# Two-layer trunk: spatial gating, dilated attention, gated feed-forward, split-precision matmuls

A Trainium2 kernel in Tile, and a series of changes to it. Each change is traced through the code, then its result is given.

The kernel runs two layers over 256 rows. Each weight block of 512 columns is streamed by DMA in chunks of two K tiles, split by ScalarE and VectorE into high and low halves (`wh`, `wl`, four slots each), and multiplied into two PSUM tiles `Z`, three matmuls per K tile and row half. After a block its `done` generator becomes a job that reads `Z`, applies norms, rotary factors, gating or attention, and transposes the result into operands for later blocks. `Queues` models engine time: each K step adds 1284 ns to `q.pe`, and `run_jobs` resumes a job once its modelled time has passed and the backlog is small enough, so this model fixes the order in which instructions are issued. `Lease` objects limit how many `Z` pairs, temporaries, side banks and attention units are in flight, while the 30 "g" slots hold the operands without a lease.

## The inputs

The reference program's inputs, by name, type and shape:

~~~text
x: float32 [1, 256, 2048]
mix_norm: float32 [2, 2048]
w_in: float32 [2, 2048, 7168]
a_ln_g: float32 [2, 8, 128]
a_ln_b: float32 [2, 8, 128]
a_w_s: float32 [2, 8, 128, 128]
a_b_s: float32 [2, 8, 128]
q_norm: float32 [2, 128]
k_norm: float32 [2, 128]
a_out_norm: float32 [2, 1024]
b_out_norm: float32 [2, 1024]
w_out: float32 [2, 2048, 2048]
ffn_norm: float32 [2, 2048]
w_gate: float32 [2, 2048, 5632]
w_up: float32 [2, 2048, 5632]
w_down: float32 [2, 5632, 2048]
~~~

## The kernel

This version passes the check below.

~~~python
from contextlib import ExitStack
import concourse.bass as bass
import concourse.tile as tile
from concourse import mybir
from concourse._compat import with_exitstack
from concourse.masks import make_identity
F32 = mybir.dt.float32
F32R = mybir.dt.float32r
BF16 = mybir.dt.bfloat16
ACTF = mybir.ActivationFunctionType
ALU = mybir.AluOpType
P = 128
D = 2048
SEQ = 256
NT = SEQ // P
DEPTH = 2
KD = D // P
NG = 8
NH = 8
HH = 4
W = 512
D_FF = 5632
NFF = D_FF // W
KFF = D_FF // P
A_WIDTH = 1024
DIL = ((128, 1), (512, 4), (2048, 16))
NQ = len(DIL)
EPS = 1e-6
BIG = 1e30
KC = 2
RAW_BUFS = 5
W_BUFS = 4
SPLIT_AHEAD = 3
DMA_AHEAD = SPLIT_AHEAD + RAW_BUFS - 1
GEN_BUFS = 30
MM_NS = 214
MARGIN_NS = 250
BACKLOG_NS = 4000
UNIT_NS = 1500
UNITS = 3
DBG = True
class Queues:
    def __init__(self):
        self.pe = 0.0
        self.at = {"act": 0.0, "dve": 0.0, "pool": 0.0}
        self.chain = 0.0
    def spend(self, engine, ns):
        start = max(self.at[engine], self.chain, self.pe)
        self.at[engine] = start + ns
        self.chain = start + ns + 90
    def spend_pe(self, ns):
        self.pe = max(self.pe, self.chain) + ns
        self.chain = self.pe + 90
    def backlog(self):
        return max(self.at["act"], self.at["dve"]) - self.pe
class Engine:
    def __init__(self, queues, engine, name, cost):
        self._q, self._e, self._name, self._cost = queues, engine, name, cost
    def __getattr__(self, op):
        f = getattr(self._e, op)
        def call(**kw):
            n = 1
            for d in kw["out"].shape[1:]:
                n *= d
            self._q.spend(self._name, self._cost(op, n, kw))
            return f(**kw)
        return call
def act_cost(op, n, kw):
    return 90 + 0.84 * n + (0 if isinstance(kw.get("scale", 1.0), float) else 90)
def dve_cost(op, n, kw):
    if op == "bn_stats":
        n = 128
    return 70 + n * (0.52 if op == "tensor_scalar" else 1.05)
def pool_cost(op, n, kw):
    return 1000
class Lease:
    def __init__(self, q, n):
        self.q, self.free = q, [0.0] * n
    def can(self, n):
        return sum(f <= self.q.pe for f in self.free) >= n
    def take(self, n=1):
        if not self.can(n):
            yield lambda: self.can(n)
        self.free.sort()
        del self.free[:n]
    def give(self, n=1):
        self.free += [self.q.chain] * n
class Block:
    def __init__(self, src, kts, operand, done):
        self.src = src
        self.kts = kts
        self.operand = operand
        self.done = done
@with_exitstack
def trunk_kernel(ctx: ExitStack, tc: tile.TileContext, aps: dict):
    nc = tc.nc
    PSUM = bass.MemoryType.PSUM
    q = Queues()
    act = Engine(q, nc.scalar, "act", act_cost)
    dve = Engine(q, nc.vector, "dve", dve_cost)
    pool = Engine(q, nc.gpsimd, "pool", pool_cost)
    t2_lease = Lease(q, 5)
    sd_lease = Lease(q, 2)
    sc_lease = Lease(q, 1)
    unit_lease = Lease(q, UNITS)
    mm_lease = Lease(q, 2)
    const = ctx.enter_context(tc.tile_pool(name="const", bufs=1))
    gen = ctx.enter_context(tc.tile_pool(name="gen", bufs=GEN_BUFS))
    raw_p = ctx.enter_context(tc.tile_pool(name="raw_p", bufs=RAW_BUFS))
    w_p = ctx.enter_context(tc.tile_pool(name="w_p", bufs=W_BUFS))
    tmp = ctx.enter_context(tc.tile_pool(name="tmp", bufs=5))
    st_p = ctx.enter_context(tc.tile_pool(name="st_p", bufs=32))
    mm_p = ctx.enter_context(tc.tile_pool(name="mm_p", bufs=4, space=PSUM))
    sc_p = ctx.enter_context(tc.tile_pool(name="sc_p", bufs=1, space=PSUM))
    sd_p = ctx.enter_context(tc.tile_pool(name="sd_p", bufs=2, space=PSUM))
    def slot(shape, dtype, name):
        return gen.tile(shape, dtype, tag="g", name=name)
    def t2(name, shape=(P, W), dtype=F32):
        return tmp.tile(list(shape), dtype, tag="t2", name=name)
    def stat(name, shape):
        return st_p.tile(list(shape), F32, tag="st", name=name)
    def side(name, shape=(P, 2, SEQ)):
        return sd_p.tile(list(shape), F32, tag="sd", name=name)
    ident = const.tile([P, P], F32, name="ident")
    mhalf = const.tile([P, 16], F32, name="mhalf")
    junk = const.tile([P, W], BF16, name="junk")
    masks = const.tile([P, NQ, P + SEQ], BF16, name="masks")
    cs = const.tile([P, 2, NT, P], F32, name="cs")
    mixg = const.tile([P, DEPTH, KD], F32, name="mixg")
    ffng = const.tile([P, DEPTH, KD], F32, name="ffng")
    aog = const.tile([P, DEPTH, NG], F32, name="aog")
    bog = const.tile([P, DEPTH, NH], F32, name="bog")
    bs = const.tile([P, DEPTH, NG], F32, name="bs")
    xs = [const.tile([P, D], F32, name=f"xs{t}") for t in range(NT)]
    def rsqrt(out, in_, scale, n):
        flat = 1
        for d in n:
            flat *= d
        s = stat("rsq", [P, *n])
        e = mhalf[:, :flat]
        if len(n) == 2:
            e = e.rearrange("p (a b) -> p a b", a=n[0])
        dve.tensor_scalar(out=s, in0=in_, scalar1=scale, scalar2=EPS, op0=ALU.mult, op1=ALU.add)
        pool.tensor_tensor(out=out, in0=s, in1=e, op=ALU.pow)
    def pause(ns):
        q.chain = max(q.chain, q.pe) + ns
        yield
    class Job:
        def __init__(self, steps, limit):
            self.steps = steps
            self.limit = limit
            self.t = q.pe
            self.when = None
        def step(self):
            saved, q.chain = q.chain, self.t
            try:
                self.when = next(self.steps)
            except StopIteration:
                jobs.remove(self)
            self.t, q.chain = q.chain, saved
    jobs = []
    def add(steps, limit=BACKLOG_NS):
        jobs.append(Job(steps, limit))
        jobs.sort(key=lambda job: -job.limit)
    def run_jobs(extra=0):
        for job in list(jobs):
            if job.t + MARGIN_NS <= q.pe and (job.when is None or job.when()):
                if q.backlog() <= job.limit + extra:
                    job.step()
    def drain(ready):
        stuck = 0
        while not ready():
            assert stuck < 2000, "operand is never made"
            stuck += 1
            q.pe += 100
            if DBG: print("drain", round(q.pe), q.at, len(jobs), [(round(j.t), j.steps.__name__, j.steps.gi_frame.f_lineno) for j in jobs][:3])
            run_jobs(1000)
    def split_scaled(hi, lo, src, g):
        act.activation(out=hi, in_=src, func=ACTF.Copy, scale=g)
        dve.scalar_tensor_tensor(
            out=lo, in0=src, scalar=g, in1=hi.bitcast(F32), op0=ALU.mult, op1=ALU.subtract)
    def transpose_pair(src_of, c0, name):
        tp = side(name)
        for i in range(2):
            for t in range(NT):
                q.spend_pe(108)
                nc.tensor.transpose(
                    out=tp[:, i, t * P:(t + 1) * P], in_=src_of(t)[:, (c0 + i) * P:(c0 + i + 1) * P],
                    identity=ident)
        return tp
    def quad_T(src_of, put, g_of, name):
        yield from sd_lease.take(2)
        hi = slot([P, 4, SEQ], F32R, name + "h")
        lo = slot([P, 4, SEQ], F32R, name + "l")
        tps = [transpose_pair(src_of, 2 * pr, name + "p") for pr in range(2)]
        yield
        for pr in range(2):
            tp = tps[pr]
            if g_of is None:
                sl = slice(2 * pr, 2 * pr + 2)
                act.activation(out=hi[:, sl, :], in_=tp, func=ACTF.Copy)
                dve.tensor_tensor(
                    out=lo[:, sl, :], in0=tp, in1=hi[:, sl, :].bitcast(F32), op=ALU.subtract)
            else:
                for i in range(2):
                    k = 2 * pr + i
                    split_scaled(hi[:, k, :], lo[:, k, :], tp[:, i, :], g_of(k))
            sd_lease.give()
            if pr == 0:
                yield
        put(hi, lo)
    class Layer:
        pass
    layers = [Layer() for _ in range(DEPTH)]
    for l, L in enumerate(layers):
        L.l = l
        L.xT = {}
        L.fT = {}
        L.aT = {}
        L.bT = {}
        L.hT = {}
        L.kv = {}
        L.s = {}
        L.tab_ready = False
    def operand(table):
        def get(kt, t):
            drain(lambda: kt // 4 in table)
            hi, lo = table[kt // 4]
            sl = slice(t * P, (t + 1) * P)
            return hi[:, kt % 4, sl], lo[:, kt % 4, sl]
        return get
    def row_scale(ssq, n, width, name):
        r = const.tile([P, NT], F32, name=name)
        s = stat("rs", [P, NT])
        dve.tensor_reduce(out=s, in_=ssq, axis=mybir.AxisListType.X, op=ALU.add)
        rsqrt(r, s, 1.0 / width, (NT,))
        return r
    def layer_consts(L):
        l = L.l
        yield from pause(9000)
        yield from t2_lease.take(2)
        L.tab = slot([P, 4, NT, P], F32, "tab")
        g = [t2("gn", (P, 2, P)) for _ in range(2)]
        for i, nm in enumerate(("k_norm", "q_norm")):
            nc.sync.dma_start(out=g[i], in_=aps[nm][l].partition_broadcast(P))
        yield from pause(6000)
        for i in range(2):
            for j in range(2):
                for t in range(NT):
                    dve.scalar_tensor_tensor(
                        out=L.tab[:, 2 * i + j, t, :], in0=cs[:, j, t, :],
                        scalar=1.0 if i == 0 else -(P ** -0.5), in1=g[i][:, j, :],
                        op0=ALU.mult, op1=ALU.mult)
            t2_lease.give()
            yield
        L.tab_ready = True
        yield from pause(9000)
        L.lng = slot([P, A_WIDTH], F32, "lng")
        L.lnb = slot([P, A_WIDTH], F32, "lnb")
        L.wsT = slot([P, NG, P], F32, "wsT")
        nc.sync.dma_start(out=L.lng, in_=aps["a_ln_g"][l].partition_broadcast(P))
        nc.sync.dma_start(out=L.lnb, in_=aps["a_ln_b"][l].partition_broadcast(P))
        nc.sync.dma_start(out=L.wsT, in_=aps["a_w_s"][l])
        yield from pause(9000)
        pool.affine_select(
            out=L.wsT, in_=L.wsT, pattern=[[0, NG], [1, P]], compare_op=ALU.is_ge, fill=0.0,
            base=0, channel_multiplier=-1)
    def qk_done(L, half, which):
        def job(Z):
            i = 0 if which == "k" else 1
            yield lambda: hasattr(L, "r")
            ssq = stat("qss", [P, NT, HH])
            for t in range(NT):
                for h in range(HH):
                    act.activation(
                        out=junk[:, :P], in_=Z[t][:, h * P:(h + 1) * P], func=ACTF.Square,
                        scale=L.r[:, t:t + 1], accum_out=ssq[:, t, h:h + 1])
                yield
            f = stat("qf", [P, NT, HH])
            rsqrt(f, ssq, 1.0 / P, (NT, HH))
            yield lambda: L.tab_ready
            yield from t2_lease.take(4)
            f2 = stat("qf2", [P, NT, HH])
            for t in range(NT):
                dve.tensor_scalar(
                    out=f2[:, t, :], in0=f[:, t, :], scalar1=L.r[:, t:t + 1], scalar2=None,
                    op0=ALU.mult)
            ro = []
            pns = []
            for t in range(NT):
                pn = t2("pn", (P, HH, P))
                dve.tensor_tensor(
                    out=pn, in0=Z[t].rearrange("p (h d) -> p h d", h=HH),
                    in1=f2[:, t, :].unsqueeze(2).to_broadcast([P, HH, P]), op=ALU.mult)
                pns.append(pn)
                yield
            mm_lease.give()
            for t in range(NT):
                pn = pns[t]
                o = t2("ro", (P, HH, P))
                A = L.tab[:, 2 * i, t, :]
                B = L.tab[:, 2 * i + 1, t, :]
                hf = P // 2
                for a, b in ((0, hf), (hf, 0)):
                    dve.tensor_tensor(
                        out=o[:, :, a:a + hf], in0=pn[:, :, b:b + hf],
                        in1=B[:, a:a + hf].unsqueeze(1).to_broadcast([P, HH, hf]), op=ALU.mult)
                yield
                dve.tensor_tensor(
                    out=pn, in0=pn, in1=A.unsqueeze(1).to_broadcast([P, HH, P]), op=ALU.mult)
                dve.tensor_tensor(out=o, in0=o, in1=pn, op=ALU.add)
                t2_lease.give()
                ro.append(o.rearrange("p h d -> p (h d)"))
                yield
            yield from sd_lease.take(2)
            dst = slot([P, HH, SEQ], F32, f"{which}T")
            tps = [transpose_pair(lambda t: ro[t], 2 * pr, "qkp") for pr in range(2)]
            t2_lease.give(2)
            yield
            for pr in range(2):
                act.activation(out=dst[:, 2 * pr:2 * pr + 2, :], in_=tps[pr], func=ACTF.Copy)
                sd_lease.give()
            L.kv[half, which] = dst
        return job
    def v_done(L, half):
        def job(Z):
            v = slot([P, NT, W], F32, "v")
            for t in range(NT):
                act.activation(out=v[:, t, :], in_=Z[t], func=ACTF.Copy, scale=L.r[:, t:t + 1])
            mm_lease.give()
            L.kv[half, "v"] = v
            b_out = slot([P, NT, W], F32, "b_out")
            L.kv[half, "b"] = b_out
            yield lambda: all((half, w) in L.kv for w in ("k", 0, 1, 2))
            units = [(h, t) for h in range(HH) for t in range(NT)]
            left = [len(units)]
            for h, t in units:
                yield from unit_lease.take()
                yield from sc_lease.take()
                add(attn_unit(L, half, h, t, left), UNIT_NS)
                yield
            yield lambda: not left[0]
            for t in range(NT):
                act.activation(
                    out=junk, in_=b_out[:, t, :], func=ACTF.Square,
                    accum_out=L.bss[:, t, half:half + 1])
            yield
            if half == 1:
                L.r_b = row_scale(L.bss, 2, 1024, f"rb{L.l}")
            yield from quad_T(
                lambda t: b_out[:, t, :], lambda hi, lo: L.bT.__setitem__(half, (hi, lo)),
                lambda k: bog[:, L.l, half * HH + k:half * HH + k + 1], "bT")
        return job
    def attn_unit(L, half, h, t, left):
        n = (t + 1) * P
        kT = L.kv[half, "k"]
        v = L.kv[half, "v"]
        s = slot([P, NQ + 1, n], F32, "s")
        p = slot([P, NQ + 1, n], F32, "p")
        ps = s[:, NQ, :]
        pT = p[:, NQ, :].rearrange("p (c k) -> p c k", k=P)
        sc = sc_p.tile([P, NQ, SEQ], F32, tag="sc", name="sc")
        for g in range(NQ):
            q.spend_pe(1.67 * n)
            nc.tensor.matmul(
                out=sc[:, g, :n], lhsT=L.kv[half, g][:, h, t * P:(t + 1) * P], rhs=kT[:, h, :n],
                start=True, stop=True)
        yield
        m = stat("m", [P, 1])
        moff = 0 if t == 0 else P
        dve.tensor_tensor_reduce(
            out=s[:, :NQ, :], in0=sc[:, :, :n], in1=masks[:, :, moff:moff + n], scale=1.0,
            scalar=3.0e38, op0=ALU.add, op1=ALU.min, accum_out=m)
        sc_lease.give()
        lsum = stat("l", [P, 1])
        act.activation(
            out=p[:, :NQ, :], in_=s[:, :NQ, :], func=ACTF.Exp, scale=-1.0, bias=m, accum_out=lsum)
        yield
        dve.tensor_tensor(out=ps, in0=p[:, 0, :], in1=p[:, 1, :], op=ALU.add)
        dve.tensor_tensor(out=ps, in0=ps, in1=p[:, 2, :], op=ALU.add)
        rl = stat("rl", [P, 1])
        dve.reciprocal(out=rl, in_=lsum)
        yield
        yield from sd_lease.take()
        tp = side("pT", (P, t + 1, P))
        for c in range(t + 1):
            q.spend_pe(108)
            nc.tensor.transpose(out=tp[:, c, :], in_=ps[:, c * P:(c + 1) * P], identity=ident)
        yield
        act.activation(out=pT, in_=tp, func=ACTF.Copy)
        sd_lease.give()
        yield
        yield from sd_lease.take()
        o = side("o", (P, P))
        for c in range(t + 1):
            q.spend_pe(214)
            nc.tensor.matmul(
                out=o, lhsT=pT[:, c, :], rhs=v[:, c, h * P:(h + 1) * P], start=c == 0, stop=c == t)
        yield
        act.activation(
            out=L.kv[half, "b"][:, t, h * P:(h + 1) * P], in_=o, func=ACTF.Copy, scale=rl)
        sd_lease.give()
        unit_lease.give()
        left[0] -= 1
    def gv_done(L, blk):
        def job(Z):
            yield from t2_lease.take(2)
            vh = slot([P, NT, HH, P], F32, "vh")
            vg = []
            for t in range(NT):
                a = t2("vg")
                act.activation(out=a, in_=Z[t], func=ACTF.Gelu, scale=L.r[:, t:t + 1])
                vg.append(a)
            mm_lease.give()
            yield
            mv = stat("mv", [P, NT, HH, 2])
            for t in range(NT):
                for g in range(HH):
                    bst = stat("bst", [P, 6])
                    dve.bn_stats(out=bst, in_=vg[t][:, g * P:(g + 1) * P])
                    dve.bn_aggr(out=mv[:, t, g, :], in_=bst)
                yield
            rstd = stat("rstd", [P, NT, HH])
            rsqrt(rstd, mv[:, :, :, 1], 1.0, (NT, HH))
            yield
            for t in range(NT):
                for g in range(HH):
                    dve.tensor_scalar(
                        out=vh[:, t, g, :], in0=vg[t][:, g * P:(g + 1) * P],
                        scalar1=mv[:, t, g, 0:1], scalar2=rstd[:, t, g:g + 1],
                        op0=ALU.subtract, op1=ALU.mult)
                t2_lease.give()
                yield
                flat = vh[:, t, :, :].rearrange("p h d -> p (h d)")
                sl = slice(blk * W, (blk + 1) * W)
                dve.tensor_tensor(out=flat, in0=flat, in1=L.lng[:, sl], op=ALU.mult)
                dve.tensor_tensor(out=flat, in0=flat, in1=L.lnb[:, sl], op=ALU.add)
                yield
            L.kv["vh", blk] = vh
        return job
    def gu_done(L, blk):
        def job(Z):
            ug = slot([P, NT, HH, P], F32, "ug")
            for t in range(NT):
                act.activation(
                    out=ug[:, t, :, :].rearrange("p h d -> p (h d)"), in_=Z[t], func=ACTF.Gelu,
                    scale=L.r[:, t:t + 1])
            mm_lease.give()
            yield lambda: ("vh", blk) in L.kv
            vh = L.kv["vh", blk]
            yield from sd_lease.take(2)
            ao = slot([P, NT, HH, P], F32, "ao")
            gts = [side("gt", (P, 2, NT, P)) for pr in range(2)]
            for g in range(HH):
                q.spend_pe(427)
                nc.tensor.matmul(
                    out=gts[g // 2][:, g % 2, :, :], lhsT=L.wsT[:, blk * HH + g, :],
                    rhs=vh[:, :, g, :], start=True, stop=True)
            yield
            for g in range(HH):
                dve.scalar_tensor_tensor(
                    out=ao[:, :, g, :], in0=gts[g // 2][:, g % 2, :, :],
                    scalar=bs[:, L.l, blk * HH + g:blk * HH + g + 1], in1=ug[:, :, g, :],
                    op0=ALU.add, op1=ALU.mult)
                if g % 2:
                    sd_lease.give()
            yield
            rows = [ao[:, t, :, :].rearrange("p h d -> p (h d)") for t in range(NT)]
            for t in range(NT):
                act.activation(
                    out=junk, in_=rows[t], func=ACTF.Square, accum_out=L.ass[:, t, blk:blk + 1])
            yield from quad_T(
                lambda t: rows[t], lambda hi, lo: L.aT.__setitem__(blk, (hi, lo)),
                lambda k: aog[:, L.l, blk * HH + k:blk * HH + k + 1], "aT")
            if blk == 1:
                L.r_a = row_scale(L.ass, 2, 1024, f"ra{L.l}")
        return job
    def x_columns(j, ssq, table, g_of, scale_done):
        cols = slice(j * W, (j + 1) * W)
        for t in range(NT):
            act.activation(
                out=junk, in_=xs[t][:, cols], func=ACTF.Square, accum_out=ssq[:, t, j:j + 1])
        yield from quad_T(
            lambda t: xs[t][:, cols], lambda hi, lo: table.__setitem__(j, (hi, lo)),
            lambda k: g_of(4 * j + k), "xT")
        if j == D // W - 1:
            scale_done()
    def wout_done(L, j, part):
        def job(Z):
            yield lambda: hasattr(L, "r_" + part)
            cols = slice(j * W, (j + 1) * W)
            r = L.r_a if part == "a" else L.r_b
            for t in range(NT):
                dve.scalar_tensor_tensor(
                    out=xs[t][:, cols], in0=Z[t], scalar=r[:, t:t + 1], in1=xs[t][:, cols],
                    op0=ALU.mult, op1=ALU.add)
            mm_lease.give()
            yield
            if part == "a":
                def scale_done():
                    L.r2 = row_scale(L.fss, 4, D, f"r2{L.l}")
                yield from x_columns(
                    j, L.fss, L.fT, lambda k: ffng[:, L.l, k:k + 1], scale_done)
        return job
    def gate_done(L, j):
        def job(Z):
            yield lambda: hasattr(L, "r2")
            yield from t2_lease.take(2)
            s = [t2("s") for t in range(NT)]
            for t in range(NT):
                act.activation(out=s[t], in_=Z[t], func=ACTF.Silu, scale=L.r2[:, t:t + 1])
            mm_lease.give()
            L.s[j] = s
        return job
    def up_done(L, j):
        def job(Z):
            s = L.s.pop(j)
            for t in range(NT):
                dve.scalar_tensor_tensor(
                    out=s[t], in0=Z[t], scalar=L.r2[:, t:t + 1], in1=s[t],
                    op0=ALU.mult, op1=ALU.mult)
            mm_lease.give()
            yield
            yield from quad_T(
                lambda t: s[t], lambda hi, lo: L.hT.__setitem__(j, (hi, lo)), None, "hT")
            t2_lease.give(2)
        return job
    def down_done(L, j):
        def job(Z):
            cols = slice(j * W, (j + 1) * W)
            for t in range(NT):
                dve.tensor_tensor(
                    out=xs[t][:, cols], in0=Z[t], in1=xs[t][:, cols], op=ALU.add)
                if L.l == DEPTH - 1:
                    nc.sync.dma_start(out=aps["out"][t * P:(t + 1) * P, cols], in_=xs[t][:, cols])
            mm_lease.give()
            if L.l == DEPTH - 1:
                return
            yield
            N = layers[L.l + 1]
            def scale_done():
                N.r = row_scale(N.xss, 4, D, f"r1{N.l}")
            yield from x_columns(j, N.xss, N.xT, lambda k: mixg[:, N.l, k:k + 1], scale_done)
        return job
    blocks = []
    for l, L in enumerate(layers):
        L.xss = const.tile([P, NT, 4], F32, name=f"xss{l}")
        L.fss = const.tile([P, NT, 4], F32, name=f"fss{l}")
        L.ass = const.tile([P, NT, 2], F32, name=f"ass{l}")
        L.bss = const.tile([P, NT, 2], F32, name=f"bss{l}")
        kd = list(range(KD))
        order = []
        for half in range(2):
            order.append((10 + half, qk_done(L, half, "k")))
            for g in range(NQ):
                order.append((4 + 2 * g + half, qk_done(L, half, g)))
            order.append((12 + half, v_done(L, half)))
        for blk in range(2):
            order.append((2 + blk, gv_done(L, blk)))
            order.append((blk, gu_done(L, blk)))
        for j, done in order:
            blocks.append(Block(aps["w_in"][l, j], kd, operand(L.xT), done))
        blocks[-len(order)].first = L
        for j, part in ((0, "b"), (1, "b"), (0, "a"), (1, "a"), (2, "b"), (2, "a"), (3, "b"), (3, "a")):
            kts = list(range(8)) if part == "a" else list(range(8, 16))
            tab = operand(L.aT if part == "a" else L.bT)
            blocks.append(Block(
                aps["w_out"][l, j], kts, (lambda kt, t, tab=tab: tab(kt % 8, t)), wout_done(L, j, part)))
        for j in range(NFF):
            blocks.append(Block(aps["w_gate"][l, j], kd, operand(L.fT), gate_done(L, j)))
            blocks.append(Block(aps["w_up"][l, j], kd, operand(L.fT), up_done(L, j)))
        for j in range(D // W):
            blocks.append(Block(aps["w_down"][l, j], list(range(KFF)), operand(L.hT), down_done(L, j)))
    chunks = []
    for b in blocks:
        for i in range(0, len(b.kts), KC):
            chunks.append((b, b.kts[i]))
    raw_t = {}
    split_t = {}
    n_dma = [0]
    n_split = [0]
    def dma_to(i):
        while n_dma[0] <= min(i, len(chunks) - 1):
            b, kt = chunks[n_dma[0]]
            r = raw_p.tile([P, KC, W], F32, tag="raw", name="raw")
            nc.sync.dma_start(out=r, in_=b.src[kt // KC])
            raw_t[n_dma[0]] = r
            n_dma[0] += 1
    def split_to(i):
        while n_split[0] <= min(i, len(chunks) - 1):
            n = n_split[0]
            dma_to(n)
            r = raw_t.pop(n)
            wh = w_p.tile([P, KC, W], F32R, tag="wh", name="wh")
            wl = w_p.tile([P, KC, W], F32R, tag="wl", name="wl")
            saved, q.chain = q.chain, q.pe
            act.activation(out=wh, in_=r, func=ACTF.Copy)
            dve.tensor_tensor(out=wl, in0=r, in1=wh.bitcast(F32), op=ALU.subtract)
            q.chain = saved
            split_t[n] = (wh, wl)
            n_split[0] += 1
    def first_xT(L):
        nc.sync.dma_start(out=mixg, in_=aps["mix_norm"])
        stage = []
        for j in range(4):
            a = slot([P, 4, SEQ], F32, "xstage")
            nc.sync.dma_start(out=a, in_=aps["xT"][j])
            stage.append(a)
            dma_to(j)
        for j in range(4):
            hi = slot([P, 4, SEQ], F32R, "xTh")
            lo = slot([P, 4, SEQ], F32R, "xTl")
            for k in range(4):
                split_scaled(
                    hi[:, k, :], lo[:, k, :], stage[j][:, k, :], mixg[:, 0, 4 * j + k:4 * j + k + 1])
            L.xT[j] = (hi, lo)
            split_to(j)
    def first_r(L):
        yield from pause(6000)
        nc.sync.dma_start(out=cs, in_=aps["cs"])
        for t in range(NT):
            yield from pause(3000)
            nc.sync.dma_start(out=xs[t], in_=aps["x"][t * P:(t + 1) * P, :])
        yield from pause(3000)
        for t in range(NT):
            for j in range(4):
                act.activation(
                    out=junk, in_=xs[t][:, j * W:(j + 1) * W], func=ACTF.Square,
                    accum_out=L.xss[:, t, j:j + 1])
            yield
        L.r = row_scale(L.xss, 4, D, "r10")
        yield from pause(12000)
        for dst, nm in ((ffng, "ffn_norm"), (aog, "a_out_norm"), (bog, "b_out_norm"),
                        (bs, "a_b_s"), (masks, "masks")):
            nc.sync.dma_start(out=dst, in_=aps[nm])
    with tc.manual_schedule():
        make_identity(nc, ident)
        nc.vector.memset(mhalf, -0.5)
        first_xT(layers[0])
        q.pe = max(q.at["act"], q.at["dve"]) - 9000
        print('start',q.pe,q.at)
        q.chain = q.pe
        add(first_r(layers[0]))
        c = 0
        for b in blocks:
            first = getattr(b, "first", None)
            if first is not None:
                add(layer_consts(first))
            drain(lambda: mm_lease.free)
            mm_lease.free.pop()
            Z = [mm_p.tile([P, W], F32, tag="mm", name=f"Z{t}") for t in range(NT)]
            for n, kt in enumerate(b.kts):
                if n % KC == 0:
                    split_to(c + SPLIT_AHEAD)
                    dma_to(c + DMA_AHEAD)
                    wh, wl = split_t.pop(c)
                    c += 1
                k = n % KC
                for t in range(NT):
                    hi, lo = b.operand(kt, t)
                    nc.tensor.matmul(out=Z[t], lhsT=hi, rhs=wh[:, k, :], start=n == 0, stop=False)
                    nc.tensor.matmul(out=Z[t], lhsT=hi, rhs=wl[:, k, :], start=False, stop=False)
                    nc.tensor.matmul(
                        out=Z[t], lhsT=lo, rhs=wh[:, k, :], start=False, stop=n == len(b.kts) - 1)
                q.pe += 3 * NT * MM_NS
                run_jobs()
            add(b.done(Z))
        drain(lambda: not jobs)
def _lay_w(a):
    import numpy as np
    l, k, n = a.shape
    a = a.reshape(l, k // (P * KC), KC, P, n // W, W)
    return np.ascontiguousarray(a.transpose(0, 4, 1, 3, 2, 5))
def _constants():
    import ml_dtypes
    import numpy as np
    f = np.float32
    pos = np.arange(SEQ, dtype=f)
    inv = f(1.0) / (f(10000.0) ** (np.arange(0, P, 2, dtype=f) / f(P)))
    ang = (pos[:, None] * inv[None, :]).astype(f)
    cos, sin = np.cos(ang).astype(f), np.sin(ang).astype(f)
    cs = np.stack([np.concatenate([cos, cos], 1), np.concatenate([-sin, sin], 1)])
    cs = np.ascontiguousarray(cs.reshape(2, NT, P, P).transpose(2, 0, 1, 3))
    d = np.arange(SEQ)[:, None] - np.arange(SEQ)[None, :]
    m = np.stack([(d >= 0) & (d % r == 0) & (d <= w) for w, r in DIL], 1)
    m = np.where(m, f(0), f(BIG))
    m = np.concatenate([m[:P, :, :P], m[P:, :, :]], 2)
    return cs, m.astype(ml_dtypes.bfloat16)
def kernel(**inputs):
    import numpy as np
    import concourse.bacc as bacc
    from concourse.bass_utils import run_bass_kernel_spmd
    a = {k: np.asarray(v) for k, v in inputs.items()}
    x = a["x"].reshape(SEQ, D)
    def per_row(g):
        return np.ascontiguousarray(g.reshape(DEPTH, -1, P).transpose(2, 0, 1))
    def with_swap(g):
        h = P // 2
        return np.ascontiguousarray(
            np.stack([g, np.concatenate([g[:, h:], g[:, :h]], 1)], 1)).reshape(DEPTH, 2 * P)
    cs, masks = _constants()
    arrays = {
        "x": np.ascontiguousarray(x),
        "xT": np.ascontiguousarray(x.T.reshape(4, 4, P, SEQ).transpose(0, 2, 1, 3)),
        "mix_norm": per_row(a["mix_norm"]),
        "ffn_norm": per_row(a["ffn_norm"]),
        "a_out_norm": per_row(a["a_out_norm"]),
        "b_out_norm": per_row(a["b_out_norm"]),
        "a_b_s": per_row(a["a_b_s"]),
        "a_ln_g": a["a_ln_g"].reshape(DEPTH, A_WIDTH),
        "a_ln_b": a["a_ln_b"].reshape(DEPTH, A_WIDTH),
        "a_w_s": np.ascontiguousarray(a["a_w_s"].transpose(0, 3, 1, 2)),
        "q_norm": with_swap(a["q_norm"]),
        "k_norm": with_swap(a["k_norm"]),
        "w_in": _lay_w(a["w_in"]),
        "w_out": _lay_w(a["w_out"]),
        "w_gate": _lay_w(a["w_gate"]),
        "w_up": _lay_w(a["w_up"]),
        "w_down": _lay_w(a["w_down"]),
        "cs": cs,
        "masks": masks,
    }
    nc = bacc.Bacc("TRN2", target_bir_lowering=False, num_devices=1)
    aps, feed = {}, {}
    for name, arr in arrays.items():
        feed[f"in_{name}"] = arr
        aps[name] = nc.dram_tensor(
            f"in_{name}", arr.shape, mybir.dt.from_np(arr.dtype), kind="ExternalInput").ap()
    aps["out"] = nc.dram_tensor("out_0", (SEQ, D), F32, kind="ExternalOutput").ap()
    with tile.TileContext(nc) as tc:
        trunk_kernel(tc, aps)
    res = run_bass_kernel_spmd(nc, [feed], core_ids=[0])
    return res.results[0]["out_0"].reshape(1, SEQ, D)
~~~

## The check

Each version is built for the chip and then run in the instruction-level simulator with its race detector on. The run must end, and the outputs must be finite and agree with the reference within bounds. A version can fail by a data race (a PSUM bank conflict among them), a semaphore race, a deadlock, NaN or inf, wrong values, a read of memory that it has not written, or a refusal by the build. The simulator fills memory that was never written with NaN and refuses most reads of bytes that still belong to an earlier tile. Tile gives a tile its slot at its first write; tiles of one tag take their slots in the order in which the code first writes them, while other ready work may be reordered; a deadlock over slots is found when the kernel is built.

## Change 1, to the kernel above

~~~diff
--- before.py
+++ after.py
@@ -35,8 +35,7 @@
 GEN_BUFS = 30
 MM_NS = 214
 MARGIN_NS = 250
-BACKLOG_NS = 4000
-UNIT_NS = 1500
+BACKLOG_NS = 2500
 UNITS = 3
 DBG = True
 class Queues:
@@ -146,9 +145,8 @@
         q.chain = max(q.chain, q.pe) + ns
         yield
     class Job:
-        def __init__(self, steps, limit):
+        def __init__(self, steps):
             self.steps = steps
-            self.limit = limit
             self.t = q.pe
             self.when = None
         def step(self):
@@ -159,13 +157,12 @@
                 jobs.remove(self)
             self.t, q.chain = q.chain, saved
     jobs = []
-    def add(steps, limit=BACKLOG_NS):
-        jobs.append(Job(steps, limit))
-        jobs.sort(key=lambda job: -job.limit)
-    def run_jobs(extra=0):
+    def add(steps):
+        jobs.append(Job(steps))
+    def run_jobs(limit=BACKLOG_NS):
         for job in list(jobs):
             if job.t + MARGIN_NS <= q.pe and (job.when is None or job.when()):
-                if q.backlog() <= job.limit + extra:
+                if q.backlog() <= limit:
                     job.step()
     def drain(ready):
         stuck = 0
@@ -174,7 +171,7 @@
             stuck += 1
             q.pe += 100
             if DBG: print("drain", round(q.pe), q.at, len(jobs), [(round(j.t), j.steps.__name__, j.steps.gi_frame.f_lineno) for j in jobs][:3])
-            run_jobs(1000)
+            run_jobs(1e9)
     def split_scaled(hi, lo, src, g):
         act.activation(out=hi, in_=src, func=ACTF.Copy, scale=g)
         dve.scalar_tensor_tensor(
@@ -337,7 +334,7 @@
             for h, t in units:
                 yield from unit_lease.take()
                 yield from sc_lease.take()
-                add(attn_unit(L, half, h, t, left), UNIT_NS)
+                add(attn_unit(L, half, h, t, left))
                 yield
             yield lambda: not left[0]
             for t in range(NT):
@@ -616,12 +613,11 @@
             L.xT[j] = (hi, lo)
             split_to(j)
     def first_r(L):
-        yield from pause(6000)
+        yield from pause(12000)
+        for t in range(NT):
+            nc.sync.dma_start(out=xs[t], in_=aps["x"][t * P:(t + 1) * P, :])
+            yield from pause(5000)
         nc.sync.dma_start(out=cs, in_=aps["cs"])
-        for t in range(NT):
-            yield from pause(3000)
-            nc.sync.dma_start(out=xs[t], in_=aps["x"][t * P:(t + 1) * P, :])
-        yield from pause(3000)
         for t in range(NT):
             for j in range(4):
                 act.activation(
@@ -637,8 +633,7 @@
         make_identity(nc, ident)
         nc.vector.memset(mhalf, -0.5)
         first_xT(layers[0])
-        q.pe = max(q.at["act"], q.at["dve"]) - 9000
-        print('start',q.pe,q.at)
+        q.pe = max(q.at.values())
         q.chain = q.pe
         add(first_r(layers[0]))
         c = 0
~~~

The change gives all jobs one backlog limit of 2500 ns in order of addition, lifts the limit inside `drain`, starts the modelled `q.pe` later, and moves the `cs` load in `first_r` behind the `xs` loads and longer pauses. Two things are to be checked: whether the DMA into `cs` is issued before `layer_consts` reads it, and whether the "g" slots are released in time under the new job order.

A K step adds 3·2·214 = 1284 ns to `q.pe` and then calls `run_jobs()`; a job resumes once `job.t + MARGIN_NS <= q.pe`. `layer_consts` enters `pause(9000)` at step 1, loads `g` and enters `pause(6000)` at step 9, and at step 14 issues the multiplies with `in0=cs[:, j, t, :]`. The weight splits leave a backlog of about 900 ns at most, so the limit of 2500 does not hold it back.

`first_r` enters `yield from pause(12000)` at step 1 as well. It loads `xs[0]` at step 11, waits 5000 ns, loads `xs[1]` at step 16, waits 5000 ns again, and issues `nc.sync.dma_start(out=cs, in_=aps["cs"])` at step 21. No other line writes `cs`. The multiply stands seven steps ahead of the only write, so no dependency makes it wait, and it reads bytes of `cs` that were never written. A chip would build a wrong `L.tab`.

The "g" slots do not enter here: by step 14 only four `xstage` tiles, eight `xT` tiles and `tab` have used them, 13 of 30.

Verdict: it reads memory that it has not written, or goes out of bounds.

Result: the version read memory that it had not written, or went out of bounds.

~~~text
RuntimeError: Attempt to read data for sbuf tensor cs_86 (id: 10) accessed memory that's uninitialized
~~~

## Change 2, to the kernel above

~~~diff
--- before.py
+++ after.py
@@ -671,6 +671,20 @@
     l, k, n = a.shape
     a = a.reshape(l, k // (P * KC), KC, P, n // W, W)
     return np.ascontiguousarray(a.transpose(0, 4, 1, 3, 2, 5))
+def _in_order():
+    u, gv, q, k, v = 0, NG, 2 * NG, 2 * NG + NQ * NH, 2 * NG + (NQ + 1) * NH
+    order = []
+    for half in range(2):
+        for pair in range(2):
+            h = half * HH + pair * 2
+            for base in (k, q, q + NH, q + 2 * NH):
+                order += [base + h, base + h + 1]
+            if pair == 0:
+                order += [v + half * HH + i for i in range(HH)]
+    for blk in range(2):
+        for base in (gv, u):
+            order += [base + blk * HH + i for i in range(HH)]
+    return order
 def _constants():
     import ml_dtypes
     import numpy as np
@@ -712,7 +726,8 @@
         "a_w_s": np.ascontiguousarray(a["a_w_s"].transpose(0, 3, 1, 2)),
         "q_norm": with_swap(a["q_norm"]),
         "k_norm": with_swap(a["k_norm"]),
-        "w_in": _lay_w(a["w_in"]),
+        "w_in": _lay_w(
+            a["w_in"].reshape(DEPTH, D, -1, P)[:, :, _in_order(), :].reshape(DEPTH, D, -1)),
         "w_out": _lay_w(a["w_out"]),
         "w_gate": _lay_w(a["w_gate"]),
         "w_up": _lay_w(a["w_up"]),
~~~

The change reorders the 128-column groups of `w_in` on the host through a new `_in_order` before `_lay_w` cuts them into blocks, and leaves the device code as it was. Two things are to be checked: whether `_in_order` names each column group of `w_in` exactly once, and whether each block index in `order` still selects the columns that its `done` job expects.

`w_in` has 56 groups of 128 columns. In `_in_order` the bases are `u` = 0, `gv` = 8, `q` = 16, `k` = 40 and `v` = 48. Each half appends 2·8 + 4 = 20 entries and the last loop 16, together 56. Every `k`, `q` and `v` head appears once, and so does every `gv` and `u` group. The list is a permutation, and the reshapes keep the array's size.

`_lay_w` then cuts four successive groups into one block of W = 512 columns. Block 0 now holds groups 40, 41, 16, 17, and block 10 holds groups 8 to 11. The device list still says `order.append((10 + half, qk_done(L, half, "k")))`, so for half 0 the key job reads gate groups 8 to 11. `(12 + half, v_done(L, half))` reads groups 12 to 15, also gate columns, and `(blk, gu_done(L, blk))` with `blk` 0 reads two key heads and two query heads.

No line on the device maps the new positions back. Keys, values and gates are built from the wrong projections, so finite but wrong values reach `out`.

Verdict: it gives wrong values.

Result: the version gave wrong values.

~~~text
output 0 (1, 256, 2048): relative error 1.390e+00 (under 2e-2 is asked for); farthest at (0, 1, 556): -73.56106567382812 for 31.118825912475586
~~~

## Change 3, to the kernel above

~~~diff
--- before.py
+++ after.py
@@ -616,12 +616,11 @@
             L.xT[j] = (hi, lo)
             split_to(j)
     def first_r(L):
-        yield from pause(6000)
+        yield from pause(12000)
+        for t in range(NT):
+            nc.sync.dma_start(out=xs[t], in_=aps["x"][t * P:(t + 1) * P, :])
+            yield from pause(5000)
         nc.sync.dma_start(out=cs, in_=aps["cs"])
-        for t in range(NT):
-            yield from pause(3000)
-            nc.sync.dma_start(out=xs[t], in_=aps["x"][t * P:(t + 1) * P, :])
-        yield from pause(3000)
         for t in range(NT):
             for j in range(4):
                 act.activation(
@@ -637,8 +636,7 @@
         make_identity(nc, ident)
         nc.vector.memset(mhalf, -0.5)
         first_xT(layers[0])
-        q.pe = max(q.at["act"], q.at["dve"]) - 9000
-        print('start',q.pe,q.at)
+        q.pe = max(q.at.values())
         q.chain = q.pe
         add(first_r(layers[0]))
         c = 0
@@ -646,8 +644,6 @@
             first = getattr(b, "first", None)
             if first is not None:
                 add(layer_consts(first))
-            drain(lambda: mm_lease.free)
-            mm_lease.free.pop()
             Z = [mm_p.tile([P, W], F32, tag="mm", name=f"Z{t}") for t in range(NT)]
             for n, kt in enumerate(b.kts):
                 if n % KC == 0:
~~~

The change lengthens the pauses in `first_r`, loads `xs` before `cs`, starts `q.pe` later, and drops the wait on `mm_lease` before each block allocates `Z`. Two things are to be checked: whether every reader of an older `Z` is issued before matmuls that reuse its "mm" slot can block it, and whether the DMA into `cs` is issued before `layer_consts` reads it.

Each block writes two "mm" tiles and `mm_p` has four slots, so block 2 needs those of block 0, freed by the two `pn` products of its `qk_done`. That job waits for `L.r`. At 1284 ns per step `first_r` leaves its pauses at steps 11, 16 and 21, squares at 21 and 24, and sets `L.r` at 27. `qk_done` runs at 27, 29 and 31, issues `pn` for `Z[0]` at 34 and, after a `yield`, for `Z[1]` at 35.

Block 2 starts at step 33. Its `Z[0]` gets a slot; its `Z[1]` finds four held: its own `Z[0]`, block 1's pair, block 0's `Z[1]`. Step 35 opens with the split of chunk 20. Its `wh` needs a slot held by chunks 16 to 19, and chunk 16 is freed by matmuls behind the stuck one. Its `wl` reads that `wh` and precedes the second `pn` on VectorE, a strict FIFO by the Trainium skill's PSUM page. The circle closes.

`layer_consts` also reads `cs` at step 14, before its DMA at 21. That shows only at run; the deadlock stops the build first.

Verdict: it deadlocks.

Result: the version deadlocked.

~~~text
DeadlockException: Deadlock detected!
Tile wh_556 (needed by I-558, InstActivation from kernel.py::66) is waiting for a slot of tag 'wh' (without tag= or offset=, a tile's tag is its name) of pool 'w_p' (bufs=4); all of that tag's slots are held by wh_452, wh_481, wh_503, wh_527.
Tile raw_584 (needed by I-585, InstDMACopy from kernel.py::586) is waiting for a slot of tag 'raw' (without tag= or offset=, a tile's tag is its name) of pool 'raw_p' (bufs=5); all of that tag's slots are held by raw_456, raw_485, raw_507, raw_531, raw_560.
Tile Z1_526 (needed by I-536, InstMatmult from kernel.py::657) is waiting for a slot of tag 'mm' of pool 'mm_p' (bufs=4); all of that tag's slots are held by Z0_345, Z0_525, Z1_183, Z1_346.
If the tiles on a line above must be live at the same time, raise bufs= for their tag or give some of them another tag.
[cut]
~~~

## Change 4, to the kernel above

~~~diff
--- before.py
+++ after.py
@@ -35,10 +35,8 @@
 GEN_BUFS = 30
 MM_NS = 214
 MARGIN_NS = 250
-BACKLOG_NS = 4000
-UNIT_NS = 1500
+BACKLOG_NS = 2500
 UNITS = 3
-DBG = True
 class Queues:
     def __init__(self):
         self.pe = 0.0
@@ -103,7 +101,6 @@
     sd_lease = Lease(q, 2)
     sc_lease = Lease(q, 1)
     unit_lease = Lease(q, UNITS)
-    mm_lease = Lease(q, 2)
     const = ctx.enter_context(tc.tile_pool(name="const", bufs=1))
     gen = ctx.enter_context(tc.tile_pool(name="gen", bufs=GEN_BUFS))
     raw_p = ctx.enter_context(tc.tile_pool(name="raw_p", bufs=RAW_BUFS))
@@ -146,9 +143,8 @@
         q.chain = max(q.chain, q.pe) + ns
         yield
     class Job:
-        def __init__(self, steps, limit):
+        def __init__(self, steps):
             self.steps = steps
-            self.limit = limit
             self.t = q.pe
             self.when = None
         def step(self):
@@ -159,13 +155,12 @@
                 jobs.remove(self)
             self.t, q.chain = q.chain, saved
     jobs = []
-    def add(steps, limit=BACKLOG_NS):
-        jobs.append(Job(steps, limit))
-        jobs.sort(key=lambda job: -job.limit)
-    def run_jobs(extra=0):
+    def add(steps):
+        jobs.append(Job(steps))
+    def run_jobs(limit=BACKLOG_NS):
         for job in list(jobs):
             if job.t + MARGIN_NS <= q.pe and (job.when is None or job.when()):
-                if q.backlog() <= job.limit + extra:
+                if q.backlog() <= limit:
                     job.step()
     def drain(ready):
         stuck = 0
@@ -173,8 +168,7 @@
             assert stuck < 2000, "operand is never made"
             stuck += 1
             q.pe += 100
-            if DBG: print("drain", round(q.pe), q.at, len(jobs), [(round(j.t), j.steps.__name__, j.steps.gi_frame.f_lineno) for j in jobs][:3])
-            run_jobs(1000)
+            run_jobs(1e9)
     def split_scaled(hi, lo, src, g):
         act.activation(out=hi, in_=src, func=ACTF.Copy, scale=g)
         dve.scalar_tensor_tensor(
@@ -294,7 +288,6 @@
                     in1=f2[:, t, :].unsqueeze(2).to_broadcast([P, HH, P]), op=ALU.mult)
                 pns.append(pn)
                 yield
-            mm_lease.give()
             for t in range(NT):
                 pn = pns[t]
                 o = t2("ro", (P, HH, P))
@@ -327,7 +320,6 @@
             v = slot([P, NT, W], F32, "v")
             for t in range(NT):
                 act.activation(out=v[:, t, :], in_=Z[t], func=ACTF.Copy, scale=L.r[:, t:t + 1])
-            mm_lease.give()
             L.kv[half, "v"] = v
             b_out = slot([P, NT, W], F32, "b_out")
             L.kv[half, "b"] = b_out
@@ -337,7 +329,7 @@
             for h, t in units:
                 yield from unit_lease.take()
                 yield from sc_lease.take()
-                add(attn_unit(L, half, h, t, left), UNIT_NS)
+                add(attn_unit(L, half, h, t, left))
                 yield
             yield lambda: not left[0]
             for t in range(NT):
@@ -411,7 +403,6 @@
                 a = t2("vg")
                 act.activation(out=a, in_=Z[t], func=ACTF.Gelu, scale=L.r[:, t:t + 1])
                 vg.append(a)
-            mm_lease.give()
             yield
             mv = stat("mv", [P, NT, HH, 2])
             for t in range(NT):
@@ -445,7 +436,6 @@
                 act.activation(
                     out=ug[:, t, :, :].rearrange("p h d -> p (h d)"), in_=Z[t], func=ACTF.Gelu,
                     scale=L.r[:, t:t + 1])
-            mm_lease.give()
             yield lambda: ("vh", blk) in L.kv
             vh = L.kv["vh", blk]
             yield from sd_lease.take(2)
@@ -494,7 +484,6 @@
                 dve.scalar_tensor_tensor(
                     out=xs[t][:, cols], in0=Z[t], scalar=r[:, t:t + 1], in1=xs[t][:, cols],
                     op0=ALU.mult, op1=ALU.add)
-            mm_lease.give()
             yield
             if part == "a":
                 def scale_done():
@@ -509,7 +498,6 @@
             s = [t2("s") for t in range(NT)]
             for t in range(NT):
                 act.activation(out=s[t], in_=Z[t], func=ACTF.Silu, scale=L.r2[:, t:t + 1])
-            mm_lease.give()
             L.s[j] = s
         return job
     def up_done(L, j):
@@ -519,7 +507,6 @@
                 dve.scalar_tensor_tensor(
                     out=s[t], in0=Z[t], scalar=L.r2[:, t:t + 1], in1=s[t],
                     op0=ALU.mult, op1=ALU.mult)
-            mm_lease.give()
             yield
             yield from quad_T(
                 lambda t: s[t], lambda hi, lo: L.hT.__setitem__(j, (hi, lo)), None, "hT")
@@ -533,7 +520,6 @@
                     out=xs[t][:, cols], in0=Z[t], in1=xs[t][:, cols], op=ALU.add)
                 if L.l == DEPTH - 1:
                     nc.sync.dma_start(out=aps["out"][t * P:(t + 1) * P, cols], in_=xs[t][:, cols])
-            mm_lease.give()
             if L.l == DEPTH - 1:
                 return
             yield
@@ -616,12 +602,11 @@
             L.xT[j] = (hi, lo)
             split_to(j)
     def first_r(L):
-        yield from pause(6000)
+        yield from pause(12000)
+        for t in range(NT):
+            nc.sync.dma_start(out=xs[t], in_=aps["x"][t * P:(t + 1) * P, :])
+            yield from pause(5000)
         nc.sync.dma_start(out=cs, in_=aps["cs"])
-        for t in range(NT):
-            yield from pause(3000)
-            nc.sync.dma_start(out=xs[t], in_=aps["x"][t * P:(t + 1) * P, :])
-        yield from pause(3000)
         for t in range(NT):
             for j in range(4):
                 act.activation(
@@ -637,8 +622,7 @@
         make_identity(nc, ident)
         nc.vector.memset(mhalf, -0.5)
         first_xT(layers[0])
-        q.pe = max(q.at["act"], q.at["dve"]) - 9000
-        print('start',q.pe,q.at)
+        q.pe = max(q.at.values())
         q.chain = q.pe
         add(first_r(layers[0]))
         c = 0
@@ -646,8 +630,6 @@
             first = getattr(b, "first", None)
             if first is not None:
                 add(layer_consts(first))
-            drain(lambda: mm_lease.free)
-            mm_lease.free.pop()
             Z = [mm_p.tile([P, W], F32, tag="mm", name=f"Z{t}") for t in range(NT)]
             for n, kt in enumerate(b.kts):
                 if n % KC == 0:
~~~

The change removes `mm_lease` and the debug print, replaces per-job limits with one backlog limit that `drain` lifts, starts `q.pe` later, and loads `xs` before `cs` after longer pauses. Two things are to be checked: whether `layer_consts` reads `cs` only after its DMA is issued, and whether readers of an older `Z` are issued before matmuls that reuse its "mm" slot can block them.

From the starting `q.pe`, at 1284 ns per K step, `layer_consts` passes `pause(9000)` at step 9 and `pause(6000)` at step 14, where it multiplies by `cs`. `first_r` loads `xs` at steps 11 and 16 and `cs` only at 21. This read precedes its write, a fault that needs a run to appear.

The build meets another fault earlier. `first_r` squares rows at steps 21 and 24 and sets `L.r` at 27; the backlog is under 2500 at every step where one of these jobs is due. Block 0's `qk_done` then issues `pn` for `Z[0]` at step 34 and, one `yield` later, for `Z[1]` at 35. With no lease, block 2 begins at step 33. Its matmul into `Z[1]` waits on four "mm" slots: its own `Z[0]`, both of block 1, and block 0's `Z[1]`.

Block 0's `Z[1]` is freed by the second `pn`. Ahead of that on VectorE stands the `wl` subtraction of chunk 20, split at the top of step 35. It reads a `wh` that ScalarE cannot write, as chunks 16 to 19 hold all four slots. Chunk 16 is freed only by matmuls queued behind the waiting one, so nothing moves.

Verdict: it deadlocks.

Result: the version deadlocked.

~~~text
DeadlockException: Deadlock detected!
Tile wh_556 (needed by I-558, InstActivation from kernel.py::64) is waiting for a slot of tag 'wh' (without tag= or offset=, a tile's tag is its name) of pool 'w_p' (bufs=4); all of that tag's slots are held by wh_452, wh_481, wh_503, wh_527.
Tile raw_584 (needed by I-585, InstDMACopy from kernel.py::572) is waiting for a slot of tag 'raw' (without tag= or offset=, a tile's tag is its name) of pool 'raw_p' (bufs=5); all of that tag's slots are held by raw_456, raw_485, raw_507, raw_531, raw_560.
Tile Z1_526 (needed by I-536, InstMatmult from kernel.py::643) is waiting for a slot of tag 'mm' of pool 'mm_p' (bufs=4); all of that tag's slots are held by Z0_345, Z0_525, Z1_183, Z1_346.
If the tiles on a line above must be live at the same time, raise bufs= for their tag or give some of them another tag.
[cut]
~~~

## Change 5, to the kernel above

~~~diff
--- before.py
+++ after.py
@@ -337,7 +337,7 @@
             for h, t in units:
                 yield from unit_lease.take()
                 yield from sc_lease.take()
-                add(attn_unit(L, half, h, t, left), UNIT_NS)
+                add(attn_unit(L, half, h, t, left))
                 yield
             yield lambda: not left[0]
             for t in range(NT):
~~~

The change adds each `attn_unit` job with the default limit `BACKLOG_NS` in place of `UNIT_NS`, so the units sort equally with the other jobs and run at a larger backlog. Two things are to be checked: whether the "g" slots taken by `s` and `p` can be released without waiting on later work, and whether jobs asking `sd_lease` for two slots still obtain them.

In `attn_unit`, `s` is last read by the transposes of `ps` and `p` by the matmuls on `pT`, all issued before `unit_lease.give()`. `UNITS = 3` therefore keeps at most six of these slots open. Beside them stand eight `xT` tiles, `tab`, `lng`, `lnb` and `wsT`, and six tiles per half (`k`, three queries, `v`, `b_out`): 12 + 12 + 6 = 30, which is `GEN_BUFS`. A `bT` pair comes only at `left[0] == 0`, when five tiles of its half are finished. The first `vh` follows six blocks after half 0's units start, over 120 µs; a unit costs VectorE at most about 1.6 µs, and the limit of 4000 admits units more readily than 1500. Each release thus stands earlier in issue order than the write that needs it.

A unit holds one `sd_lease` slot from its transposes or matmuls to the following `act.activation`, and waits for no other lease in between. `quad_T`, `qk_done` and `gu_done` take both slots in one step and also give them back without a further wait. Each half has only eight units, so a job asking for two is served, and `mm_lease` is given before any of these waits.

Verdict: it passes the check.

Result: the version passed the check.

## Change 6, on top of change 5

~~~diff
--- before.py
+++ after.py
@@ -35,8 +35,7 @@
 GEN_BUFS = 30
 MM_NS = 214
 MARGIN_NS = 250
-BACKLOG_NS = 4000
-UNIT_NS = 1500
+BACKLOG_NS = 2500
 UNITS = 3
 DBG = True
 class Queues:
@@ -146,9 +145,8 @@
         q.chain = max(q.chain, q.pe) + ns
         yield
     class Job:
-        def __init__(self, steps, limit):
+        def __init__(self, steps):
             self.steps = steps
-            self.limit = limit
             self.t = q.pe
             self.when = None
         def step(self):
@@ -159,13 +157,12 @@
                 jobs.remove(self)
             self.t, q.chain = q.chain, saved
     jobs = []
-    def add(steps, limit=BACKLOG_NS):
-        jobs.append(Job(steps, limit))
-        jobs.sort(key=lambda job: -job.limit)
-    def run_jobs(extra=0):
+    def add(steps):
+        jobs.append(Job(steps))
+    def run_jobs(limit=BACKLOG_NS):
         for job in list(jobs):
             if job.t + MARGIN_NS <= q.pe and (job.when is None or job.when()):
-                if q.backlog() <= job.limit + extra:
+                if q.backlog() <= limit:
                     job.step()
     def drain(ready):
         stuck = 0
@@ -174,7 +171,7 @@
             stuck += 1
             q.pe += 100
             if DBG: print("drain", round(q.pe), q.at, len(jobs), [(round(j.t), j.steps.__name__, j.steps.gi_frame.f_lineno) for j in jobs][:3])
-            run_jobs(1000)
+            run_jobs(1e9)
     def split_scaled(hi, lo, src, g):
         act.activation(out=hi, in_=src, func=ACTF.Copy, scale=g)
         dve.scalar_tensor_tensor(
~~~

The change removes the per-job limit and the sort from `Job` and `add`, sets one backlog limit of 2500 ns in `run_jobs`, and lets `drain` run jobs at practically any backlog. Two things are to be checked: whether every call of `add` and `run_jobs` fits the new signatures, and whether the resulting order of first writes lets the "g" slots be released in time.

`add` now takes one argument. Its calls pass `first_r(layers[0])`, `layer_consts(first)`, `b.done(Z)` and, in the version it starts from, `attn_unit(L, half, h, t, left)` without a limit. `run_jobs` is called as `run_jobs()` and `run_jobs(1e9)`. No line still reads `job.limit` or `UNIT_NS`. `first_r` stays ahead of `layer_consts` in the list and its `pause(6000)` before `cs` is shorter than 9000 + 6000, so `cs` is loaded first.

Slots in the attention phase: eight `xT`, `tab`, `lng`, `lnb` and `wsT` make 12; two halves of six make 12; `UNITS = 3` units with `s` and `p` make 6, together 30 of 30. More "g" tiles come with `vh`, six blocks after half 0's units start. Per block of 20.5 µs VectorE spends about 9.2 µs on splits and 5.2 µs on `qk_done`; the remaining 6 µs fit three units of 1.6 µs, so eight finish well before. After that half 0 holds at most `b_out` and its `bT` pair. A split alone leaves a backlog near 900 ns, below 2500, and a drain runs jobs at practically any backlog, so the units keep advancing.

Verdict: it passes the check.

Result: the version passed the check.
